# A change to a kernel

A Trainium2 kernel in raw Bass. Each change is traced through the code before it is run; then its result is given, and at the end why.

## The inputs

From the reference program:

~~~python
D_MODEL = 1024
BATCH = 1
SEQ = 512
DEPTH = 2
D_MIX = D_MODEL
D_CONV = D_MIX // 2
CONV_WIDTH = 31
CONV_PAD = CONV_WIDTH // 2
HEAD_DIM = 64
N_Q_HEADS = (D_MIX - D_CONV) // HEAD_DIM
N_KV_HEADS = 2
GQA_GROUP = N_Q_HEADS // N_KV_HEADS
D_ATTN = N_Q_HEADS * HEAD_DIM
D_KV = N_KV_HEADS * HEAD_DIM
D_IN = 2 * D_CONV + D_ATTN + 2 * D_KV
WINDOW = 128
BLOCK = 128
D_FF = 2816
EPS = 1e-6
kernel_name = "hybrid_conformer_conv_swa_alibi_macaron"
_drawn_inputs = setup_inputs
def setup_inputs(seed: int = 0) -> dict:
    key = jax.random.key(seed)
    ks = jax.random.split(key, 24)
    f32 = jnp.float32
    def nrm(k, shape, scale):
        return jax.random.normal(k, shape, f32) * scale
    def gain(k, shape):
        return 1.0 + 0.02 * jax.random.normal(k, shape, f32)
    return {
        "x": jax.random.normal(ks[0], (BATCH, SEQ, D_MODEL), f32),
        "ffn1_norm": gain(ks[1], (DEPTH, D_MODEL)),
        "ffn1_w_gate": nrm(ks[2], (DEPTH, D_MODEL, D_FF), D_MODEL ** -0.5),
        "ffn1_w_up": nrm(ks[3], (DEPTH, D_MODEL, D_FF), D_MODEL ** -0.5),
        "ffn1_w_down": nrm(ks[4], (DEPTH, D_FF, D_MODEL), D_FF ** -0.5),
        "mix_norm": gain(ks[5], (DEPTH, D_MODEL)),
        "w_in": nrm(ks[6], (DEPTH, D_MODEL, D_IN), D_MODEL ** -0.5),
        "conv_w": nrm(ks[7], (DEPTH, CONV_WIDTH, D_CONV), CONV_WIDTH ** -0.5),
        "conv_b": nrm(ks[8], (DEPTH, D_CONV), 0.01),
        "conv_ln_g": gain(ks[9], (DEPTH, D_CONV)),
        "conv_ln_b": nrm(ks[10], (DEPTH, D_CONV), 0.01),
        "attn_sink": nrm(ks[11], (DEPTH, N_Q_HEADS), 0.5),
        "out_norm_conv": gain(ks[12], (DEPTH, D_CONV)),
        "out_norm_attn": gain(ks[13], (DEPTH, D_ATTN)),
        "w_out": nrm(ks[14], (DEPTH, D_MIX, D_MODEL), D_MIX ** -0.5),
        "ffn2_norm": gain(ks[15], (DEPTH, D_MODEL)),
        "ffn2_w_gate": nrm(ks[16], (DEPTH, D_MODEL, D_FF), D_MODEL ** -0.5),
        "ffn2_w_up": nrm(ks[17], (DEPTH, D_MODEL, D_FF), D_MODEL ** -0.5),
        "ffn2_w_down": nrm(ks[18], (DEPTH, D_FF, D_MODEL), D_FF ** -0.5),
        "final_norm": gain(ks[19], (D_MODEL,)),
    }
def setup_inputs(seed=0):
    import zlib
    import numpy as np
    out = dict(_drawn_inputs(seed))
    spreads = {}
    factors = {'ffn1_norm': 4.496,
     'conv_b': 3.895,
     'conv_ln_g': 12.707,
     'conv_ln_b': 27.69,
     'out_norm_conv': 18.704,
     'out_norm_attn': 16.702,
     'ffn2_norm': 7.03,
     'final_norm': 8.002}
    for name, (base, spread) in spreads.items():
        noise = np.random.default_rng([zlib.crc32(name.encode()), seed]).standard_normal(out[name].shape)
        drawn = base * np.exp(spread * noise) if base else spread * noise
        out[name] = __import__('jax').numpy.asarray(drawn.astype(out[name].dtype))
    for name, factor in factors.items():
        out[name] = (out[name] * factor).astype(out[name].dtype)
    return out
~~~

## The kernel

This version passes the check below. Parts that the changes do not touch are left out, as marked.

~~~python
import math
from contextlib import ExitStack
import numpy as np
import concourse.bass as bass
from concourse import mybir
P = 128
D_MODEL, SEQ, DEPTH, D_FF = 1024, 512, 2, 2816
D_CONV, CONV_WIDTH, HEAD_DIM = 512, 31, 64
N_Q_HEADS, N_KV_HEADS = 8, 2
GROUP = N_Q_HEADS // N_KV_HEADS
CONV_PAD = CONV_WIDTH // 2
EPS = 1e-6
MASKED = 1e30
ND = D_MODEL // P
NF = D_FF // P
NC = D_CONV // P
NB = SEQ // P
RING = 4
LINE = 64
BANKS = 4
DOWN = (6, 6, 5, 5)
assert sum(DOWN) == NF
IN_TILES = ["g0", "a0", "g1", "a1", "g2", "a2", "g3", "a3", "k", "q0", "q1", "q2", "q3", "v"]
# ... lines 24 to 29 stand in the diff
FFN_TURNS, MIX_TURNS = 2 * NF, 24
LAYER_TURNS = 2 * FFN_TURNS + MIX_TURNS
OUT_A_TURN, OUT_C_TURN = 16, 24
SCALED = [t for t, name in enumerate(IN_TILES) if name[0] in "gkq"]
assert LAYER_SLOTS % RING == 0 and LAYER_TURNS % BANKS == 0
STATS = ["ffn1", "mix", "mean", "var", "attn", "conv", "ffn2"]
ROOTS = ["ffn1", "mix", "var", "attn", "conv", "ffn2"]
BY_TOKEN = ["var", "attn", "conv"]
G_MIX, G_FFN2, G_NEXT = 0, 8, 16
CONV_W = 24
CONV_B = CONV_W + NC * CONV_WIDTH
LN_G, LN_B, G_CONV, G_ATTN = CONV_B + 4, CONV_B + 8, CONV_B + 12, CONV_B + 16
SINK = CONV_B + 20
N_PAR = SINK + N_Q_HEADS
# ... lines 44 to 48 left out
def keys_of(b):
    first = max(0, b - 1)
# ... lines 51 to 56 left out
UNITS = [(g, c) for g in range(N_GROUPS) for c in range(GROUP)]
LEAD = 3 * GROUP
# ... lines 59 to 65 left out
def attention_turns():
    turns = [("scores", *unit) for unit in UNITS[:LEAD]]
# ... lines 68 to 95 left out
def encoder(nc, xT, first_gain, params, w_gu, w_down, w_in, w_out, out):
    with ExitStack() as ctx:
        def sb(name, shape, dt=F32, stack=ctx, align=32):
            return stack.enter_context(nc.sbuf_tensor(name, shape, dt, align_bytes=align))
        def sem(name):
            return ctx.enter_context(nc.semaphore(name))
        zero = sb("zero", [P, 1])
        std_token = sb("std_token", [P, NB])
        rstd_token = sb("rstd_token", [P, 2, NB])
        q_scale = sb("q_scale", [P, NC])
        eps = sb("eps", [P, 1])
        gain0 = sb("gain0", [P, ND])
        par = sb("par", [P, N_PAR])
# ... lines 109 to 117 left out
        xs_hi = sb("xs_hi", [P, ND, SEQ], F32R)
        xs_lo = sb("xs_lo", [P, ND, SEQ], F32R)
# ... lines 120 to 122 left out
        work = sb("work", [P, BANKS, SEQ])
        sq = sb("sq", [P, SEQ])
        sq_sum = sb("sq_sum", [P, SEQ])
        pool_taps = sb("pool_taps", [P, SEQ])
        std = sb("std", [P, SEQ])
        rstd = sb("rstd", [P, SEQ])
        dist = sb("dist", [P, 3 * P])
        ident = sb("ident", [P, P])
# ... lines 131 to 154 left out
        LN_BANK = [6, 3, 6, 2]
# ... lines 156 to 158 left out
        with ExitStack() as region:
            result = sb("result", [P, ND, SEQ], F32, region)
# ... lines 161 to 163 left out
        bank = [ctx.enter_context(nc.psum_tensor(f"bank{i}", [P, SEQ], F32)) for i in range(8)]
        side_bank = bank[7]
# ... lines 166 to 173 left out
        hi_made = sem("hi_made")
        split = sem("split")
        used = sem("used")
# ... lines 177 to 183 left out
        x_summed = sem("x_summed")
        x_kept = sem("x_kept")
        x_half = sem("x_half")
        x_hi_made = sem("x_hi_made")
        x_split = sem("x_split")
# ... lines 189 to 191 left out
        spread = sem("spread")
        rstd_copied = sem("rstd_copied")
        squared = sem("squared")
        sq_added = sem("sq_added")
# ... lines 196 to 200 left out
        small_made = sem("small_made")
# ... lines 202 to 229 left out
        y_hi_made = sem("y_hi_made")
        y_split = sem("y_split")
        y_squared = sem("y_squared")
        centred = sem("centred")
        ln_scaled = sem("ln_scaled")
# ... lines 235 to 240 stand in the diff
        def turn_no(l, n):
            return l * LAYER_TURNS + n
        def stat_no(l, name):
            return l * len(STATS) + STATS.index(name)
        def root_no(l, name):
            return l * len(ROOTS) + ROOTS.index(name)
        def spread_no(l, name):
            return l * len(BY_TOKEN) + BY_TOKEN.index(name)
        def scaled_no(l, t):
            return l * len(SCALED) + SCALED.index(t)
        def prep_no(l, which):
            return l * 3 + which
# ... lines 253 to 256 left out
        FFNS = [(0, 0, 0, 0, "ffn1"), (FFN_SLOTS + MIX_SLOTS, FFN_TURNS + MIX_TURNS, NF, 2, "ffn2")]
        MIX_S, MIX_T = FFN_SLOTS, FFN_TURNS
        stat_bank = {"ffn1": side_bank, "mix": side_bank, "ffn2": side_bank, "attn": side_bank, "mean": bank[3], "var": bank[2], "conv": bank[3]}
# ... lines 260 to 265 left out
        V_SLOT = BANKS - 1
        block = ctx.enter_context(nc.Block())
        @block.sync
        def _(sp):
            def load(l, n, r, src, width):
                sp.wait_ge(split, slot_no(l, n) + 1)
                sp.dma_start(stage[:, r, 0:width], src).then_inc(landed[r], 16)
            def ffn_loads(l, which, base):
                with sp.Fori(0, 2 * NF // RING) as i:
                    for j in range(RING):
                        src = w_gu[bass.ds(l, 1), which, bass.ds(i * RING + j, 1)]
                        load(l, base + i * RING + j, j, src.rearrange("o t p n -> p (o t n)"), 8 * P)
                if which == 0:
                    sp.wait_ge(x_split, prep_no(l, 0) * ND + ND)
                    sp.dma_start(par[:], params[bass.ds(l, 1)].rearrange("o p n -> p (o n)")).then_inc(par_landed, 16)
                with sp.Fori(0, ND) as m:
                    at = 0
                    for j, count in enumerate(DOWN):
                        src = w_down[bass.ds(l, 1), which, bass.ds(m, 1), :, at:at + count * P]
                        load(l, base + 2 * NF + m * 4 + j, j, src.rearrange("o t p n -> p (o t n)"), count * P)
                        at += count * P
            with sp.Fori(0, DEPTH) as l:
                ffn_loads(l, 0, 0)
                for s, (t, *half) in enumerate(IN_SLOTS):
                    width = 4 * P if half else 8 * P
                    start = 4 * P * half[0] if half else 0
                    src = w_in[bass.ds(l, 1), t, :, start:start + width].rearrange("o p n -> p (o n)")
                    load(l, MIX_S + s, s % RING, src, width)
                for s in range(8):
                    src = w_out[bass.ds(l, 1), s].rearrange("o p n -> p (o n)")
# ... lines 296 to 303 stand in the diff
        def _(pool):
            pool.sem_inc(split, 1)
            nc.gpsimd.iota(dist_int[:], pattern=[[-1, 3 * P]], base=P, channel_multiplier=1).then_inc(consts_p, 1)
            nc.gpsimd.memset(ident[:], 0.0).then_inc(consts_p, 1)
            pool.wait_ge(consts_p, 2)
            nc.gpsimd.affine_select(out=ident[:], in_=ident[:], compare_op=ALU.not_equal, fill=1.0, base=0,
                                    pattern=[[-1, P]], channel_multiplier=1).then_inc(consts_p, 1)
            pool.wait_ge(consts_v, 3)
            nc.gpsimd.affine_select(out=dist[:], in_=dist[:], compare_op=ALU.is_ge, fill=MASKED, base=0,
                                    pattern=[[1, 3 * P]], channel_multiplier=-1).then_inc(consts_p, 1)
            pool.wait_ge(consts_p, 4)
            nc.gpsimd.affine_select(out=dist[:], in_=dist[:], compare_op=ALU.is_ge, fill=MASKED, base=2 * P,
                                    pattern=[[-1, 3 * P]], channel_multiplier=1).then_inc(consts_p, 1)
            def low(l, n, r):
                pool.wait_ge(hi_made, slot_no(l, n) + 1)
                nc.gpsimd.tensor_tensor(w_lo[:, r, :], stage[:, r, :], w_hi[:, r, :].bitcast(F32),
                                        ALU.subtract).then_inc(split, 1)
            def add_square(prep, m, first=False, of=sq):
                pool.wait_ge(squared, prep * ND + m + 1)
                if not first:
                    pool.wait_ge(sq_added, prep * ND + m)
                start = zero[:, 0:1].to_broadcast([P, SEQ])
                nc.gpsimd.tensor_tensor(sq_sum[:], start if first else sq_sum[:], of[:],
                                        ALU.add).then_inc(sq_added, 1)
            def ffn_steps(l, base, next_prep, last):
                with pool.Fori(0, NF // 2) as i:
                    for j in range(4):
                        low(l, base + i * 4 + j + RING, j)
                at = base + 2 * NF
                for j in range(4):
                    low(l, at + RING + j, j)
                add_square(next_prep, 0, first=True)
                with pool.Fori(1, ND - 1) as m:
                    for j in range(4):
                        low(l, at + m * 4 + RING + j, j)
                    add_square(next_prep, m)
                if not last:
                    for j in range(4):
                        low(l, at + ND * 4 + j, j)
                    add_square(next_prep, ND - 1)
            pool.wait_ge(small_made, 1)
            pool.wait_ge(x_landed[2], 16)
            pool.sem_inc(split, RING - 1)
            with pool.Fori(0, DEPTH) as l:
# ... lines 348 to 417 left out
                for s in range(4):
                    low(l, MIX_S + 16 + s + RING, s % RING)
                    for m in (2 * s, 2 * s + 1):
                        pool.wait_ge(evicted, turn_no(l, MIX_T + OUT_A_TURN + m) + 1 + BANKS)
                        nc.gpsimd.tensor_tensor(x[:, m, :], x[:, m, :], work[:, m % BANKS, :],
                                                ALU.add).then_inc(x_half, 1)
                for s in range(4):
                    for m in (2 * s, 2 * s + 1):
# ... lines 426 to 431 stand in the diff
                act.wait_ge(landed[r], uses * 16 + 16)
                act.wait_ge(used, slot_no(l, n) + 1)
                nc.scalar.activation(w_hi[:, r, :], stage[:, r, :], ACT.Copy).then_inc(hi_made, 1)
            def uses_of(l, n, r):
                return l * (LAYER_SLOTS // RING) + n
            def root(l, name, by_token=False):
                act.wait_ge(stat_made, stat_no(l, name) + 1)
                act.wait_ge(rstd_made, root_no(l, name) + 1)
                to, source = (std_token[:], stat_bank[name][:, 0:NB]) if by_token else (std[:], stat_bank[name][:])
                count = D_CONV if name in ("attn", "var", "conv") else D_MODEL
                nc.scalar.activation(to, source, ACT.Sqrt, bias=eps[:], scale=1.0 / count).then_inc(std_made, 1)
            def ffn_steps(l, base, turns, name, last):
                root(l, name)
                with act.Fori(0, NF // 2) as i:
                    for j in range(2):
                        f = i * 2 + j
                        high(l, base + f * 2 + RING, 2 * j, uses_of(l, base // RING + 1 + i, 0))
                        act.wait_ge(evicted, turn_no(l, turns + f * 2) + 1 + BANKS)
                        nc.scalar.activation(work[:, 2 * j, :], work[:, 2 * j, :], ACT.Silu).then_inc(silu_made, 1)
                        high(l, base + f * 2 + 1 + RING, 2 * j + 1, uses_of(l, base // RING + 1 + i, 0))
                at = base + 2 * NF
                def down(m):
                    for j in range(4):
                        high(l, at + m * 4 + RING + j, j, uses_of(l, at // RING + 1 + m, 0))
                with act.Fori(0, ND - 1) as m:
                    down(m)
                if not last:
                    down(ND - 1)
# ... lines 460 to 463 left out
            act.wait_ge(small_made, 1)
            nc.scalar.activation(std_token[:, 0:1], zero[:], ACT.Copy).then_inc(table_loaded, 1)
            act.wait_ge(gain_landed, 16)
            for m in range(ND):
                if m % 2 == 0:
                    act.wait_ge(x_landed[m // 2], 16)
                if m >= len(FIRST_BANKS):
                    act.wait_ge(x_split, m - len(FIRST_BANKS) + 1)
                nc.scalar.activation(gained_bank(m)[:], x[:, m, :], ACT.Copy,
                                     scale=gain0[:, m:m + 1]).then_inc(x_gained, 1)
                if m >= BY_VECTOR:
                    act.wait_ge(x_gained, m + 1)
                    nc.scalar.activation(xs_hi[:, m, :], gained_bank(m)[:], ACT.Copy).then_inc(x_high, 1)
                if m == 1:
                    high(0, 0, 0, 0)
                elif m == 5:
# ... lines 480 to 490 stand in the diff
                def tile_ready(t):
                    act.wait_ge(evicted, turn_no(l, MIX_T + t) + 1 + BANKS)
                def scaled_ready(t):
                    act.wait_ge(scaled, scaled_no(l, t) + 1)
                def gate_tanh(t):
                    scaled_ready(t)
                    nc.scalar.activation(in_bank(t)[:], in_bank(t)[:], ACT.Tanh, scale=0.5).then_inc(tanh_made, 1)
                def high_qk(t, hi):
                    scaled_ready(t)
                    nc.scalar.activation(hi, in_bank(t)[:], ACT.Copy).then_inc(qk_hi, 1)
                def high_k(t):
                    scaled_ready(t)
                    for kv in range(N_KV_HEADS):
                        rows = slice(HEAD_DIM * kv, HEAD_DIM * (kv + 1))
                        nc.scalar.activation(k_hi[rows, kv, :], in_bank(t)[rows, :], ACT.Copy).then_inc(qk_hi, 1)
# ... lines 506 to 517 left out
                def keep_factors(b):
# ... lines 519 to 521 left out
                    nc.scalar.activation(token_factors[:], att_bank("spread", b, 0)[:], ACT.Copy).then_inc(factors_kept, 1)
                def products(first, count):
                    for n in range(first, first + count):
# ... lines 525 to 530 left out
                        to = y_conv[:, c, :] if t == 0 else product[add % 3][:]
                        nc.scalar.activation(to, glu[:, c, V_TAPS + t:V_TAPS + t + SEQ], ACT.Copy,
                                             scale=par[:, at:at + 1]).then_inc(tap_product, 1)
                def keep_turned(g, c):
# ... lines 535 to 539 left out
                    nc.scalar.activation(pt[:, g % 2, 0:n, c, :], src, ACT.Copy).then_inc(pt_made, 1)
# ... lines 541 to 575 left out
                def high_attention(c, half):
                    at = slice(half * SEQ // 2, (half + 1) * SEQ // 2)
                    nc.scalar.activation(xs_hi[:, c, at], y_attn[:, c, at], ACT.Copy,
                                         scale=par[:, G_ATTN + c:G_ATTN + c + 1]).then_inc(y_hi_made, 1)
# ... lines 580 to 603 left out
                for c in range(NC):
                    nc.scalar.activation(squares[:, c, :], y_attn[:, c, :], ACT.Square).then_inc(y_squared, 1)
                def activate_channels(c):
                    to = bank[LN_BANK[c]][:]
# ... lines 608 to 610 left out
                    nc.scalar.activation(to, y_conv[:, c, :], ACT.Silu,
                                         bias=par[:, LN_B + c:LN_B + c + 1],
                                         scale=par[:, LN_G + c:LN_G + c + 1]).then_inc(ln_silu, 1)
                    act.wait_ge(ln_silu, l * NC + c + 1)
                    nc.scalar.activation(y_hi[:, c, :], to, ACT.Copy,
                                         scale=par[:, G_CONV + c:G_CONV + c + 1]).then_inc(y_hi_made, 1)
                def square_results(c):
                    nc.scalar.activation(glu[:, c, CONV_PAD:CONV_PAD + SEQ], bank[LN_BANK[c]][:],
                                         ACT.Square).then_inc(y_squared, 1)
# ... lines 620 to 628 left out
                for m in range(ND):
                    act.wait_ge(x_made, l * ND + m + 1)
                    new_x = in_bank(m)[:]
                    nc.scalar.activation(x[:, m, :], new_x, ACT.Copy).then_inc(x_copied, 1)
                    nc.scalar.activation(xs_hi[:, m, :], new_x, ACT.Copy,
                                         scale=par[:, G_FFN2 + m:G_FFN2 + m + 1]).then_inc(x_hi_made, 1)
                    act.wait_ge(sq_added, prep_no(l, 2) * ND + max(m - 1, 0))
                    act.wait_ge(x_copied, l * ND + m + 1)
                    nc.scalar.activation(x_square[m % 2][:], x[:, m, :], ACT.Square).then_inc(squared, 1)
# ... lines 638 to 644 stand in the diff
            dve.sem_inc(rstd_made, 1)
            nc.vector.memset(ones[:], 1.0).then_inc(consts_v, 1)
            dve.wait_ge(consts_p, 1)
            nc.vector.tensor_copy(dist[:], dist_int[:]).then_inc(consts_v, 1)
            dve.wait_ge(consts_v, 2)
            nc.vector.tensor_scalar(dist_neg[:], dist[:], -1.0, None, ALU.mult)
            nc.vector.memset(eps[:], EPS)
            nc.vector.memset(zero[:], 0.0)
# ... lines 653 to 656 left out
            dve.drain().then_inc(small_made, 1)
            dve.wait_ge(small_made, 1)
            nc.vector.tensor_tensor(dist[:], dist[:], dist_neg[:], ALU.max).then_inc(consts_v, 1)
            def split_x(prep, m, gain, gain_at):
                dve.wait_ge(x_hi_made, prep * ND + m + 1)
                nc.vector.scalar_tensor_tensor(chunk(xs_lo, m), chunk(x, m), column(gain, gain_at + m),
                                               chunk(xs_hi, m).bitcast(F32), ALU.mult,
                                               ALU.subtract).then_inc(x_split, 1)
            def recip(l, name):
                dve.wait_ge(std_made, root_no(l, name) + 1)
                nc.vector.reciprocal(rstd[:], std[:]).then_inc(rstd_made, 1)
            def rstd_ready(l, name):
                dve.wait_ge(rstd_made, root_no(l, name) + 2)
            def token_recip(l, name):
                dve.wait_ge(std_made, root_no(l, name) + 1)
                nc.vector.reciprocal(rstd_token[:, int(name != "var"), :], std_token[:]).then_inc(rstd_made, 1)
            def take_rstd(copy, spread_value, name):
                dve.wait_ge(spread, spread_value)
                nc.vector.tensor_copy(rstd[:], stat_bank[name][:]).then_inc(rstd_copied, 1)
                dve.wait_ge(rstd_copied, copy + 1)
            def tile_summed(l, slot):
                dve.wait_ge(used, slot_no(l, slot) + 1 + RING)
            def scale_tile(b, w, inc=1):
# ... lines 680 to 686 stand in the diff
                    for j in range(2):
                        f = i * 2 + j
                        h_no = l * 2 * NF + h_base + f
                        for part in (2 * j, 2 * j + 1):
                            tile_summed(l, base + i * 4 + part)
                            scale_tile(part, part)
                        own(l, turns + f * 2 + 1)
                        dve.wait_ge(silu_made, h_no + 1)
                        nc.vector.tensor_tensor(work[:, 2 * j + 1, :], work[:, 2 * j, :], work[:, 2 * j + 1, :],
                                                ALU.mult).then_inc(h_made, 1)
                        dve.wait_ge(h_made, h_no + 1)
                        nc.vector.tensor_scalar(chunk(h_hi, f), work[:, 2 * j + 1, :], 1.0, None,
                                                ALU.mult).then_inc(h_hi_made, 1)
                        dve.wait_ge(h_hi_made, h_no + 1)
                        nc.vector.tensor_tensor(chunk(h_lo, f), work[:, 2 * j + 1, :], chunk(h_hi, f).bitcast(F32),
                                                ALU.subtract).then_inc(h_split, 1)
                dve.wait_ge(par_landed, l * 16 + 16)
                for m in range(ND):
                    new_x, no = bank[m % BANKS][:], (2 * l + h_base // NF) * ND + m + 1
                    tile_summed(l, base + 2 * NF + m * 4 + 3)
# ... lines 707 to 713 stand in the diff
                    dve.wait_ge(sq_added, prep * ND + m)
                    nc.vector.tensor_tensor(sq[:], new_x, x[:, m, :], ALU.mult).then_inc(squared, 1)
                    dve.wait_ge(x_hi_made, prep * ND + m + 1)
                    nc.vector.scalar_tensor_tensor(xs_lo[:, m, :], new_x, par[:, gain_at + m:gain_at + m + 1],
                                                   xs_hi[:, m, :].bitcast(F32), ALU.mult,
                                                   ALU.subtract).then_inc(x_split, 1)
            def high_x(m, gain, gain_at):
                nc.vector.tensor_scalar(chunk(xs_hi, m), chunk(x, m), column(gain, gain_at + m), None,
                                        ALU.mult).then_inc(x_hi_made, 1)
            for m in range(ND):
                if m < BY_VECTOR:
                    dve.wait_ge(x_gained, m + 1)
                    nc.vector.tensor_copy(xs_hi[:, m, :], gained_bank(m)[:]).then_inc(x_hi_made, 1)
# ... lines 727 to 729 left out
                nc.vector.tensor_tensor(xs_lo[:, m, :], gained_bank(m)[:], xs_hi[:, m, :].bitcast(F32),
                                        ALU.subtract).then_inc(x_split, 1)
            dve.sem_inc(x_hi_made, ND - BY_VECTOR)
            for m in range(1, ND - 1):
                dve.wait_ge(squared, m + 1)
                if m > 1:
# ... lines 736 to 742 stand in the diff
                def in_summed(t):
                    tile_summed(l, MIX_S + (t if t < 12 else 13 + 2 * (t - 12)))
                def out_summed(slot, m):
                    if m % 2:
                        tile_summed(l, MIX_S + slot + m // 2)
                    else:
                        dve.wait_ge(half_used, l * ND + (slot - 16) + m // 2 + 1)
                def own_tile(t):
                    own(l, turn(t))
                def scale_in_place(t):
                    in_summed(t)
                    to = in_bank(t)[:]
                    if IN_TILES[t][0] == "q":
                        c = int(IN_TILES[t][1])
                        nc.vector.scalar_tensor_tensor(to, to, q_scale[:, c:c + 1], rstd[:], ALU.mult,
                                                       ALU.mult).then_inc(scaled, 1)
                    else:
                        nc.vector.tensor_tensor(to, to, rstd[:], ALU.mult).then_inc(scaled, 1)
                def open_gate(t):
                    dve.wait_ge(tanh_made, l * NC + t // 2 + 1)
                    nc.vector.scalar_tensor_tensor(gate_scale[:], in_bank(t)[:], 1.0, rstd[:], ALU.add,
                                                   ALU.mult).then_inc(evicted, 1)
                def gated(t):
                    in_summed(t)
                    own_tile(t - 1)
                    nc.vector.scalar_tensor_tensor(glu[:, t // 2, CONV_PAD:CONV_PAD + SEQ], in_bank(t)[:], 0.5,
                                                   gate_scale[:], ALU.mult, ALU.mult).then_inc(evicted, 1)
# ... lines 770 to 779 left out
                def taps(first, count):
                    for n in range(first, first + count):
                        c, t = V_ORDER[n]
                        to = conv_bank[c % 2][:]
# ... lines 784 to 792 left out
                        else:
                            dve.wait_ge(tapped, l * NC * V_TAPS + V_NO[c, t - 1] + 1)
                            nc.vector.scalar_tensor_tensor(to, h, w, to, ALU.mult, ALU.add).then_inc(tapped, 1)
# ... lines 796 to 800 left out
                def bias_scores(g, c, first_tap=0, n_taps=0):
                    b, kv = divmod(g, 2)
                    first, n = keys_of(b)
# ... lines 804 to 921 left out
                def out_a(m):
# ... lines 923 to 925 left out
                    nc.vector.tensor_tensor(work[:, m % BANKS, :], in_bank(m)[:], rstd[:],
                                            ALU.mult).then_inc(evicted, 1)
                def scale_channels(c):
                    dve.wait_ge(y_squared, l * 3 * NC + c + 1)
                    nc.vector.tensor_tensor(y_conv[:, c, :], y_conv[:, c, :], stat_bank["var"][:],
                                            ALU.mult).then_inc(ln_scaled, 1)
# ... lines 932 to 943 left out
                dve.wait_ge(spread, spread_no(l, "var") + 1)
# ... lines 945 to 965 left out
                own(l, turn(OUT_A_TURN + ND - 1))
                token_recip(l, "conv")
                take_rstd(2 * l + 1, spread_no(l, "conv") + 1, "conv")
                def split_new_x(m):
                    dve.wait_ge(x_hi_made, prep_no(l, 2) * ND + m + 1)
                    nc.vector.scalar_tensor_tensor(xs_lo[:, m, :], in_bank(m)[:], par[:, G_FFN2 + m:G_FFN2 + m + 1],
                                                   xs_hi[:, m, :].bitcast(F32), ALU.mult,
                                                   ALU.subtract).then_inc(x_split, 1)
                for m in range(ND):
                    out_summed(20, m)
                    nc.vector.tensor_tensor(in_bank(m)[:], in_bank(m)[:], rstd[:], ALU.mult).then_inc(out_scaled, 1)
                    dve.wait_ge(x_half, l * ND + m + 1)
                    dve.wait_ge(out_scaled, l * ND + m + 1)
                    nc.vector.tensor_tensor(in_bank(m)[:], in_bank(m)[:], x[:, m, :], ALU.add).then_inc(x_made, 1)
# ... lines 980 to 989 stand in the diff
        def _(pe):
            pe.sem_inc(used, RING)
            def triple(to, wh, wl, mh, ml, first, last):
                nc.tensor.matmul(to, wh, mh, start=first, stop=False)
                nc.tensor.matmul(to, wh, ml, start=False, stop=False)
                return nc.tensor.matmul(to, wl, mh, start=False, stop=last)
            def weights(r, i):
                at = slice(i * P, (i + 1) * P)
                return w_hi[:, r, at], w_lo[:, r, at]
            def take(l, n):
                pe.wait_ge(split, slot_no(l, n) + 1 + RING)
            def open_bank(l, turn):
                pe.wait_ge(evicted, turn_no(l, turn) + 1)
            def statistic(name, of):
                nc.tensor.matmul(stat_bank[name][:], ones[:], of, start=True, stop=True).then_inc(stat_made, 1)
            def x_statistic(l, name):
                pe.wait_ge(sq_added, l * 3 * ND + {"ffn1": ND, "mix": 2 * ND, "ffn2": 3 * ND}[name])
                statistic(name, sq_sum[:])
            def sum_tokens(to, of):
                for b in range(NB):
                    last = nc.tensor.matmul(to[:, b:b + 1], of[:, b * P:(b + 1) * P], ones[:, 0:1],
                                            start=True, stop=True)
                last.then_inc(stat_made, 1)
            def spread_factors(l, name):
                pe.wait_ge(rstd_made, root_no(l, name) + 2)
                to, factors = stat_bank[name], rstd_token[:, int(name != "var"), :]
                for b in range(NB):
                    last = nc.tensor.matmul(to[:, b * P:(b + 1) * P], factors[:, b:b + 1].to_broadcast([P, P]),
                                            ident[:], start=True, stop=True)
                last.then_inc(spread, 1)
            def model_tile(l, n, r, turn, b, prep=None, part=(0, ND), between=None):
                first, end = part
                take(l, n)
                if first == 0:
                    open_bank(l, turn)
                    if prep is not None:
                        pe.wait_ge(x_split, prep * ND + BANKS + 1)
                for k in range(first, end):
                    if prep is not None:
                        pe.wait_ge(x_split, prep * ND + k + 1)
                    last = triple(bank[b][:], *weights(r, k - first), xs_hi[:, k, :], xs_lo[:, k, :], k == 0,
                                  k == ND - 1)
                    if k == end - 1:
# ... lines 1033 to 1057 stand in the diff
                for m in range(ND):
                    if m < BANKS:
                        open_bank(l, turns + 2 * NF + m)
                    else:
                        pe.wait_ge(x_split, next_prep * ND + m - BANKS + 1)
                    f = 0
                    for n, count in enumerate(DOWN):
                        take(l, base + 2 * NF + m * 4 + n)
                        pe.wait_ge(h_split, l * 2 * NF + h_base + f + count)
                        for k in range(count):
                            last = triple(bank[m % BANKS][:], *weights(n, k), h_hi[:, f, :], h_lo[:, f, :], f == 0,
                                          f == NF - 1)
                            f += 1
                        last.then_inc(used, 1)
            pe.wait_ge(consts_v, 1)
            pe.wait_ge(consts_p, 3)
            for l in range(DEPTH):
                ffn_steps(l, 0, 0, 0, prep_no(l, 0), "ffn1", prep_no(l, 1))
                def in_tile(t, between=None):
                    model_tile(l, MIX_S + t, t % RING, MIX_T + t, IN_BANKS[t % BANKS], prep_no(l, 1) if t == 0 else None,
                               between=between)
                def half_tile(t, half):
                    s = 12 + 2 * (t - 12) + half
                    model_tile(l, MIX_S + s, s % RING, MIX_T + t, IN_BANKS[t % BANKS], part=(4 * half, 4 * half + 4))
                def tile_taken(t):
                    pe.wait_ge(evicted, turn_no(l, MIX_T + t) + 1 + BANKS)
# ... lines 1084 to 1092 left out
                def scores(g, c):
                    b, kv = divmod(g, 2)
                    first, n = keys_of(b)
                    k = ATT["scores", g, c]
                    q, keys = slice(b * P, (b + 1) * P), slice(first * P, (first + n) * P)
                    to = att_bank("scores", g, c)[:, 0:n * P]
# ... lines 1099 to 1104 left out
                def turn_weights(g, c):
# ... lines 1106 to 1109 left out
                    for i in range(n):
                        last = nc.tensor.transpose(att_bank("turned", g, c)[:, i * P:(i + 1) * P],
                                                   probs[g % PROBS][:, c, i * P:(i + 1) * P], ident[:])
                    last.then_inc(turned, 1)
                def weigh_values(g):
                    b, kv = divmod(g, 2)
                    first, n = keys_of(b)
# ... lines 1117 to 1119 left out
                    for i in range(n):
                        last = nc.tensor.matmul(side_bank[:], v[:, first + i, kv, :],
# ... lines 1122 to 1124 left out
                def spread_denominators(b):
                    pe.wait_ge(r_widened, (l * NB + b + 1) * N_KV_HEADS)
                    bank_taken(ATT["spread", b, 0])
                    for c in range(GROUP):
                        last = nc.tensor.matmul(att_bank("spread", b, 0)[:, c * P:(c + 1) * P],
# ... lines 1130 to 1132 left out
                def out_tile(first_slot, m, hi, lo, done, between):
                    s = first_slot + m // 2
                    for c in range(NC):
                        if m == 0:
                            pe.wait_ge(y_split, l * 3 * NC + done + c + 1)
                        last = triple(in_bank(m)[:], *weights(s % RING, 4 * (m % 2) + c),
# ... lines 1139 to 1143 left out
                def attention_tiles(between):
                    take(l, MIX_S + 16)
                    for half in range(2):
                        at = slice(half * SEQ // 2, (half + 1) * SEQ // 2)
                        for m in range(2):
                            if half == 0:
                                open_bank(l, MIX_T + OUT_A_TURN + m)
                            for c in range(NC):
                                if m == 0:
                                    pe.wait_ge(y_split, l * 3 * NC + half * NC + c + 1)
                                last = triple(in_bank(m)[:, at], *weights(16 % RING, 4 * m + c),
# ... lines 1155 to 1204 left out
                for b in range(NB):
                    last = nc.tensor.transpose(side_bank[:, b * P:(b + 1) * P], work[:, V_SLOT, b * P:(b + 1) * P],
                                               ident[:])
                last.then_inc(v_turned, 1)
# ... lines 1209 to 1223 left out
                attention_tiles({(2, 1): attention_statistic, (3, 0): lambda: spread_factors(l, "attn")})
                channel_tiles({(0, 1): conv_statistic, (1, 2): lambda: spread_factors(l, "conv")})
                pe.wait_ge(x_split, prep_no(l, 2) * ND + ND - 2)
                ffn_steps(l, FFN_SLOTS + MIX_SLOTS, FFN_TURNS + MIX_TURNS, NF, prep_no(l, 2), "ffn2", prep_no(l, 3))
            for of in (sq_sum, sq):
# ... lines 1229 to 1239 stand in the diff
def tiles_of(w, n_out):
    *lead, k, n = w.shape
    w = w.reshape(*lead, k // P, P, n // n_out, n_out)
    d = len(lead)
    w = w.transpose(*range(d), d + 2, d + 1, d, d + 3)
    return w.reshape(*lead, n // n_out, P, k // P * n_out)
def heads_paired(v, axis):
# ... lines 1247 to 1249 left out
def kernel(**inputs):
# ... lines 1251 to 1254 left out
    conv_w = a["conv_w"].transpose(0, 2, 1).reshape(DEPTH, NC, P, CONV_WIDTH).transpose(0, 2, 1, 3)
    params = np.concatenate([
        by_partition(a["mix_norm"]), by_partition(a["ffn2_norm"]), by_partition(next_norm),
        conv_w.reshape(DEPTH, P, NC * CONV_WIDTH), by_partition(a["conv_b"]), by_partition(a["conv_ln_g"]),
# ... lines 1259 to 1292 left out
~~~

## The check

Each version is built for the chip and then run in the instruction-level simulator with its race detector on. The run must end, and the outputs must be finite and agree with the reference within bounds. A version can fail by a data race, a semaphore race, a deadlock, NaN or inf, wrong values, a read of memory that it has not written, or a refusal by the build. The simulator fills memory that was never written with NaN and refuses most reads of bytes that still belong to an earlier tile. The race detector takes semaphore waits and drains, with what follows from them, as order. Queue order serves between TensorE's matmuls and transposes, except in the row-tile case below; on another engine it does not order a compute instruction's write after an earlier compute instruction's read, whatever the distance. It also counts as data races, when nothing orders them, two engines on one PSUM bank and 32-partition quadrant, reads included; two matmuls from different row tiles of one tiling mode into one bank and quadrant; and two Pool instructions in which different Q7 cores both read or both write the same 16 partitions, the cores being counted from each operand's start partition. A wait on an engine's compute instruction covers its earlier compute instructions. Most reads of SBUF or PSUM bytes last written under another tensor's name are refused, padding included.

## Change 1, to the kernel above

~~~diff
--- before.py
+++ after.py
@@ -24,6 +24,9 @@
 IN_SLOTS = [(t,) for t in range(12)] + [(12, 0), (12, 1), (13, 0), (13, 1)]
 IN_BANKS = [0, 1, 4, 5]
 FIRST_BANKS = [4, 5, 6, 7, 1, 2, 3]
+ZERO_AHEAD, ZERO_BETWEEN = 16, 2
+ZERO_SQUARE, ZERO_ROOT = 3, 1
+BY_POOL = 2
 BY_VECTOR = 6
 FFN_SLOTS, MIX_SLOTS = 2 * NF + 4 * ND, 24
 LAYER_SLOTS = 2 * FFN_SLOTS + MIX_SLOTS
@@ -235,6 +238,10 @@
         ln_silu = sem("ln_silu")
         neg_sink_made = sem("neg_sink_made")
         result_v = sem("result_v")
+        result_p = sem("result_p")
+        x_weighted = sem("x_weighted")
+        root_ready = sem("root_ready")
+        factors_copied = sem("factors_copied")
         stored = sem("stored")
         def slot_no(l, n):
             return l * LAYER_SLOTS + n
@@ -296,8 +303,11 @@
                     load(l, MIX_S + 16 + s, s % RING, src, 8 * P)
                 ffn_loads(l, 1, FFN_SLOTS + MIX_SLOTS)
             out_v = out.rearrange("(k p) n -> p k n", p=P)
-            for m in range(ND):
-                sp.wait_ge(result_v, m + 1)
+            for m in (2, 3, 4, 0, 5, 6, 1, 7):
+                if m < BY_POOL:
+                    sp.wait_ge(result_p, m + 1)
+                else:
+                    sp.wait_ge(result_v, m - BY_POOL + 1)
                 sp.dma_start(out_v[:, m, :], result[:, m, :]).then_inc(stored, 16)
             sp.wait_ge(stored, 16 * ND)
         @block.gpsimd
@@ -426,6 +436,10 @@
                         add_square(prep_no(l, 2), m, first=m == 0, of=x_square[m % 2])
                     low(l, MIX_S + 20 + s + RING, s % RING)
                 ffn_steps(l, FFN_SLOTS + MIX_SLOTS, prep_no(l, 3), last=True)
+            pool.wait_ge(x_weighted, BY_POOL)
+            pool.wait_ge(factors_copied, 1)
+            for m in range(BY_POOL):
+                nc.gpsimd.tensor_tensor(result[:, m, :], work[:, m, :], std[:], ALU.mult).then_inc(result_p, 1)
         @block.scalar
         def _(act):
             def high(l, n, r, uses):
@@ -480,11 +494,13 @@
                     high(0, 1, 1, 0)
             for l in range(DEPTH):
                 for j in range(0 if l else 2, RING):
-                    high(l, j, j, uses_of(l, 0, 0))
+                    if l or j < RING - 1:
+                        high(l, j, j, uses_of(l, 0, 0))
                 if l == 0:
                     for m in range(ND):
                         to = x_squares[:, m, :] if m < ND - 1 else sq[:]
                         nc.scalar.activation(to, x[:, m, :], ACT.Square).then_inc(squared, 1)
+                    high(0, RING - 1, RING - 1, 0)
                 ffn_steps(l, 0, 0, "ffn1", last=False)
                 def mix_high(s):
                     high(l, MIX_S + s + RING, s % RING, uses_of(l, (MIX_S + s) // RING + 1, 0))
@@ -638,7 +654,19 @@
                     if m % 2:
                         mix_high(20 + m // 2)
                 ffn_steps(l, FFN_SLOTS + MIX_SLOTS, FFN_TURNS + MIX_TURNS, "ffn2", last=True)
+            summed = (DEPTH * 2 - 1) * ND
+            for m in range(BY_POOL):
+                act.wait_ge(x_kept, summed + m + 1)
+                nc.scalar.activation(work[:, m, :], x[:, m, :], ACT.Copy,
+                                     scale=par[:, G_NEXT + m:G_NEXT + m + 1]).then_inc(x_weighted, 1)
+            nc.scalar.activation(std[:, 0:1], eps[:], ACT.Sqrt).then_inc(root_ready, 1)
+            act.wait_ge(x_summed, summed + ND)
+            act.wait_ge(sq_added, (DEPTH * 3 + 1) * ND - 1)
+            nc.scalar.activation(sq[:], bank[(ND - 1) % BANKS][:], ACT.Square).then_inc(squared, 1)
             root(DEPTH, "ffn1", by_token=True)
+            act.wait_ge(spread, spread_no(DEPTH, "var") + 1)
+            act.wait_ge(root_ready, 1)
+            nc.scalar.activation(std[:], side_bank[:], ACT.Copy).then_inc(factors_copied, 1)
         @block.vector
         def _(dve):
             dve.sem_inc(evicted, BANKS)
@@ -680,7 +708,7 @@
                 nc.vector.tensor_tensor(work[:, w, :], bank[b][:], rstd[:], ALU.mult).then_inc(evicted, inc)
             def own(l, turn):
                 dve.wait_ge(evicted, turn_no(l, turn) + 1 + BANKS)
-            def ffn_steps(l, base, turns, h_base, prep, name, gain_at):
+            def ffn_steps(l, base, turns, h_base, prep, name, gain_at, last=False):
                 recip(l, name)
                 with dve.Fori(0, NF // 2) as i:
                     rstd_ready(l, name)
@@ -707,7 +735,15 @@
                     nc.vector.scalar_tensor_tensor(new_x, new_x, 0.5, x[:, m, :], ALU.mult,
                                                    ALU.add).then_inc(x_summed, 1)
                     dve.wait_ge(x_summed, no)
+                    if last and m == ND - 1:
+                        dve.wait_ge(squared, prep * ND + ND)
                     nc.vector.tensor_copy(x[:, m, :], new_x).then_inc(x_kept, 1)
+                    if last:
+                        if m < ND - 1:
+                            dve.wait_ge(x_kept, no)
+                            dve.wait_ge(sq_added, prep * ND + m)
+                            nc.vector.tensor_tensor(sq[:], new_x, x[:, m, :], ALU.mult).then_inc(squared, 1)
+                        continue
                     nc.vector.tensor_scalar(xs_hi[:, m, :], new_x, par[:, gain_at + m:gain_at + m + 1], None,
                                             ALU.mult).then_inc(x_hi_made, 1)
                     dve.wait_ge(x_kept, no)
@@ -736,7 +772,7 @@
                     dve.wait_ge(sq_added, m)
                 nc.vector.tensor_tensor(sq_sum[:], x_squares[:, 0, :] if m == 1 else sq_sum[:], x_squares[:, m, :],
                                         ALU.add).then_inc(sq_added, 2 if m == 1 else 1)
-            with dve.Fori(0, DEPTH) as l:
+            for l in range(DEPTH):
                 ffn_steps(l, 0, 0, 0, prep_no(l, 1), "ffn1", G_MIX)
                 def turn(t):
                     return MIX_T + t
@@ -980,10 +1016,12 @@
                     if m:
                         split_new_x(m - 1)
                 split_new_x(ND - 1)
-                ffn_steps(l, FFN_SLOTS + MIX_SLOTS, FFN_TURNS + MIX_TURNS, NF, prep_no(l, 3), "ffn2", G_NEXT)
+                ffn_steps(l, FFN_SLOTS + MIX_SLOTS, FFN_TURNS + MIX_TURNS, NF, prep_no(l, 3), "ffn2", G_NEXT,
+                          last=l == DEPTH - 1)
             token_recip(DEPTH, "ffn1")
+            dve.wait_ge(x_kept, DEPTH * 2 * ND)
             dve.wait_ge(spread, spread_no(DEPTH, "var") + 1)
-            for m in range(ND):
+            for m in range(BY_POOL, ND):
                 nc.vector.scalar_tensor_tensor(result[:, m, :], x[:, m, :], par[:, G_NEXT + m:G_NEXT + m + 1],
                                                side_bank[:], ALU.mult, ALU.mult).then_inc(result_v, 1)
         @block.tensor
@@ -1033,25 +1071,42 @@
                         last.then_inc(used, 1)
                     if between and k in between:
                         between[k]()
-            def first_tile(turn):
+            def add_zeros(to, count, start):
+                for n in range(count):
+                    nc.tensor.matmul(to[:, 0:P], zero[:].to_broadcast([P, P]), ident[:], start=start, stop=start)
+            def first_tiles(turn):
+                def high_part(j, k):
+                    wh = weights(j, k)[0]
+                    nc.tensor.matmul(bank[j][:], wh, xs_hi[:, k, :], start=k == 0, stop=False)
+                    nc.tensor.matmul(bank[j][:], wh, xs_lo[:, k, :], start=False, stop=False)
                 open_bank(0, turn)
+                pe.wait_ge(small_made, 1)
+                add_zeros(bank[0], ZERO_AHEAD, True)
                 pe.wait_ge(hi_made, 1)
                 for k in range(ND):
-                    wh = weights(0, k)[0]
                     pe.wait_ge(x_split, k + 1)
-                    nc.tensor.matmul(bank[0][:], wh, xs_hi[:, k, :], start=k == 0, stop=False)
-                    nc.tensor.matmul(bank[0][:], wh, xs_lo[:, k, :], start=False, stop=False)
-                take(0, 0)
-                for k in range(ND):
-                    last = nc.tensor.matmul(bank[0][:], weights(0, k)[1], xs_hi[:, k, :], start=False, stop=k == ND - 1)
-                last.then_inc(used, 1)
+                    high_part(0, k)
+                    if k < ND // 2:
+                        add_zeros(bank[0], ZERO_BETWEEN, False)
+                    if k == ND // 2:
+                        open_bank(0, turn + 1)
+                        pe.wait_ge(hi_made, 2)
+                    if k >= ND // 2:
+                        high_part(1, 2 * k - ND)
+                        high_part(1, 2 * k - ND + 1)
+                for j in range(2):
+                    take(0, j)
+                    for k in range(ND):
+                        last = nc.tensor.matmul(bank[j][:], weights(j, k)[1], xs_hi[:, k, :], start=False,
+                                                stop=k == ND - 1)
+                    last.then_inc(used, 1)
             def ffn_steps(l, base, turns, h_base, prep, name, next_prep):
                 first = l == 0 and name == "ffn1"
                 if first:
-                    first_tile(turns)
-                for j in range(int(first), 4):
+                    first_tiles(turns)
+                for j in range(2 * int(first), 4):
                     model_tile(l, base + j, j, turns + j, j, prep if j == 0 else None,
-                               between={3: lambda: x_statistic(l, name)} if j == 2 else None)
+                               between={6 if first else 3: lambda: x_statistic(l, name)} if j == 2 else None)
                 with pe.Fori(1, NF // 2) as i:
                     for j in range(4):
                         model_tile(l, base + i * 4 + j, j, turns + i * 4 + j, j)
@@ -1229,11 +1284,13 @@
                 if of is sq_sum:
                     pe.wait_ge(sq_added, (DEPTH * 3 + 1) * ND - 1)
                 else:
+                    add_zeros(bank[0], ZERO_SQUARE, True)
                     pe.wait_ge(squared, (DEPTH * 3 + 1) * ND)
                 for b in range(NB):
                     last = nc.tensor.matmul(side_bank[:, b:b + 1], of[:, b * P:(b + 1) * P], ones[:, 0:1],
                                             start=of is sq_sum and b == 0, stop=of is sq and b == NB - 1)
             last.then_inc(stat_made, 1)
+            add_zeros(bank[0], ZERO_ROOT, True)
             spread_factors(DEPTH, "ffn1")
 def by_partition(v):
     return v.reshape(v.shape[0], -1, P).transpose(0, 2, 1)
~~~

### Trace

**Step 1. Inventory, in diff order.**
- Constants: `ZERO_AHEAD, ZERO_BETWEEN = 16, 2`, `ZERO_SQUARE, ZERO_ROOT = 3, 1`, `BY_POOL = 2`.
- Four new semaphores: `result_p`, `x_weighted`, `root_ready`, `factors_copied`.
- SP stores: order (2,3,4,0,5,6,1,7), with chunks 0 and 1 on `result_p` and the others on `result_v`.
- Pool tail: `result[:, 0..1]` from `work` times `std`.
- ACT head: `high` for slot 3 moves behind the eight squares.
- ACT tail: gains into `work[:, 0..1]`, a dummy Sqrt into `std[:, 0:1]`, the last square from bank 3 into `sq`, a copy of `side_bank` into `std`.
- DVE `ffn_steps`: a `last` flag. It adds waits, keeps the square for m<7, then `continue`.
- DVE layer loop: Fori becomes Python `range`.
- DVE tail: results only for chunks 2..7.
- PE start: `add_zeros` and `first_tiles`, banks 0 and 1; the statistic moves to k=6 of tile 2.
- PE tail: zero matmuls into bank 0 columns 0..127.

**Step 2. Stores.** Does every `result` chunk get a matching count? Pool gives `result_p` 1, 2 for m=0, 1. DVE gives `result_v` 1..6 for m=2..7. SP waits `m - BY_POOL + 1`: m=2 needs 1, m=7 needs 6. The eight stores sum to 128 = `16 * ND`. Counts agree.

**Step 3. ACT head reordering.** Could the later slot 3 block something? `hi_made` still rises slot by slot: slots 0 and 1 inside the gain loop, slot 2, the squares, slot 3. Slot 3 needs `used >= 4`, met by `pe.sem_inc(used, RING)`, and its landing, whose load waits `split >= 4`, met by 1 + 3. The squares carry no wait. The statistic in tile 2 needs `sq_added >= 8`; DVE supplies 2+1+1+1+1+1 = 7. The printed lines leave out the supplier of the eighth, but whether it sits before or after the slot 3 `low`, ACT reaches both without PE's help.

**Step 4. `first_tiles`, bank 0.** Who writes `zero` and `ident` first? `zero` is a DVE memset closed by `dve.drain().then_inc(small_made, 1)`, and PE waits `small_made` 1. `ident` is behind `pe.wait_ge(consts_p, 3)`. A [P,1] broadcast as stationary gives [128,128], output 128 columns, all fp32. The 16 start=True matmuls precede the k=0 start=True, which clears the bank's written-bits again. The middle ones use start=False after a full-width write, so they add 0·ident to columns already set. Sum unchanged. Bank 0 is not in `FIRST_BANKS`, so no gain write meets it.

**Step 5. `first_tiles`, bank 1.** `FIRST_BANKS[4]` is 1, so ACT writes chunk 4 there and DVE reads it. Does PE wait? At k=4 `x_split >= 5` has passed, and the fifth increment is DVE's subtraction of chunk 4. Then `open_bank(0, 1)` asks `evicted >= 2`, with 4 preset. `hi_made >= 2` comes from ACT at m=5, which needs nothing from PE. Parts: k=4 → 0,1; k=5 → 2,3; k=6 → 4,5; k=7 → 6,7, all at or below k, so already split. The low parts wait `split >= 5`, then `>= 6`, and give `used` 5, 6 in slot order. The statistic writes bank 7, where chunk 3 was, after `x_split >= 8`. No conflict remains.

**Step 6. DVE loop as Python range.** l becomes 0, 1, and all numbering helpers are plain arithmetic. ACT and PE already use Python loops over l. `last=l == DEPTH - 1` is now a real bool. Nothing printed needs a register l.

**Step 7. DVE in the last ffn2: l=1, `h_base` = NF, `prep` = `prep_no(1, 3)` = 6.**
For m=0, `no` = (2+1)·8+1 = 25. The sum gives `x_summed` 25, the copy gives `x_kept` 25, the square gives `squared` 49; then `continue`. The lines below it are skipped: the `x_hi_made` increment, the wait on it, and the one ending in `.then_inc(x_split, 1)`. So in this ffn `x_split` gets no increment for any m.

Who waits on the removed increments? PE's down loop, which the diff leaves untouched:

`if m < BANKS: open_bank(l, turns + 2 * NF + m)`
`else: pe.wait_ge(x_split, next_prep * ND + m - BANKS + 1)`

The call passes `prep_no(l, 3)`, which is 6 for l=1. At m=4 the wait is `x_split >= 48 + 0 + 1 = 49`; at m=7 it is 52.

**Step 8. Value of `x_split` then.** Is there surplus? Prep 0: 8 from the start loop. Preps 1 and 4: 8 each from ffn1. Preps 2 and 5: 8 each from `split_new_x`. Prep 3: 8 from ffn2 of l=0, where `last` is False. Total 48. A hidden preset is contradicted by use: `pe.wait_ge(x_split, k + 1)` guards each first chunk, and SP's `prep_no(l, 0) * ND + ND` uses the same numbering. No printed instruction of ACT, Pool or DVE raises it after 48 in the last ffn2. The new ACT tail raises `x_weighted`, `root_ready`, `squared`, `factors_copied`; none is `x_split`.

**Step 9. Consequence.** PE finishes down tiles m=0..3 and stops at m=4. DVE finishes m=0..3 (`x_kept` 28) and at m=4 stands at `tile_summed`, waiting for a `used` count PE cannot give. ACT passes `x_kept >= 26` and stops at `x_summed >= 32`. Pool waits for hi parts already issued, then for `squared` beyond 52. SP waits `result_v` 1. No engine left can raise `x_split`. This holds on every schedule.

**Step 10. Remaining tail, briefly.** ACT's read of bank 3 after `x_summed >= 32` would be kept from DVE's copy by DVE's wait `squared >= 56`. ACT's write of `sq` would follow `sq_added >= 55`. ACT's writes of `work[:, 0..1]` follow `x_kept` 25 and 26, which come after DVE's last h products. The `std[:, 0:1]` write follows the last reciprocal of `std`. The bank 0 zeros would follow `sq_added >= 55`, past DVE's m=4 reads. These are sound but mostly lie behind the stop.

**Step 11. Weighing.** No earlier race or build refusal shows up in the start-up changes: bank 1 is closed by `x_split >= 5` and `zero` by `small_made`. The one certain fault is PE's wait for `x_split` 49, whose producer the `continue` removed. The forecast is a deadlock in the last feed-forward's down projection, at output tile 4.

Verdict before the run: it deadlocks (chance of passing: 4 in 100).

### Result

The version deadlocked.

~~~text
DeadlockException: Deadlock detected!
simulate(): machine quiescent with 9 timeline(s) still parked — deadlock:
  The program has branches, so an instruction said to be still to come may never run.
  Core 0: PE is stuck at I-9658 (EventSemaphore, just before kernel.py:1031): x_split (Sem127) is 48 and must be >= 49. Everything found on this core that adds to it has run; DVE I-4351 (TensorScalarPtr, kernel.py:1007) is the last in program order.
  Core 0: ACT is stuck at I-2677 (Activation, kernel.py:448): used (Sem115) is 340 and must be >= 341. PE I-9676 (Matmult, kernel.py:1033) would add 1, but comes 18 instructions after I-9658, where PE is stuck; 15 more instructions would add to it.
  Core 0: DVE is stuck at I-4456 (TensorScalarPtr, kernel.py:735): used (Sem115) is 340 and must be >= 344. PE I-9676 (Matmult, kernel.py:1033) would add 1, but comes 18 instructions after I-9658, where PE is stuck; 15 more instructions would add to it.
  Core 0: PL is stuck at I-1302 (TensorTensor, kernel.py:329): hi_made (Sem113) is 340 and must be >= 341. ACT I-2677 (Activation, kernel.py:448) adds 1 on each pass of its loop, and ACT is stuck in that loop at I-2677; 3 more instructions would add to it.
  Core 0: SP is stuck at I-10043 (FusedRegOps, just before kernel.py:279): split (Sem114) is 344 and must be >= 345. 
~~~

## Trying a fix

Steps 7 to 9 found it: PE waits for `x_split` 49, DVE's `continue` leaves 48. A repair must signal bank release; `squared` 49 to 52 follows DVE's last read. Separately, ACT and DVE both read `side_bank` after `spread`, a bank collision, so DVE needs `factors_copied`.

~~~diff
--- before.py
+++ after.py
@@ -1021,4 +1021,5 @@
             token_recip(DEPTH, "ffn1")
             dve.wait_ge(x_kept, DEPTH * 2 * ND)
+            dve.wait_ge(factors_copied, 1)
             dve.wait_ge(spread, spread_no(DEPTH, "var") + 1)
             for m in range(BY_POOL, ND):
@@ -1115,5 +1116,6 @@
                         open_bank(l, turns + 2 * NF + m)
                     else:
-                        pe.wait_ge(x_split, next_prep * ND + m - BANKS + 1)
+                        freed = squared if l == DEPTH - 1 and name == "ffn2" else x_split
+                        pe.wait_ge(freed, next_prep * ND + m - BANKS + 1)
                     f = 0
                     for n, count in enumerate(DOWN):
~~~

DVE raises `squared` to 49..52 after its last reads of banks 0..3, without needing the tiles PE then writes, so PE proceeds. The final increment to 56 comes from ACT after `sq_added` 55, hence ordered. `token_recip` precedes DVE's new wait on `factors_copied`, so no cycle forms. The remaining risk is a fault in the tail that the deadlock hid, such as a left-out overlay of `result` or `work`. Chance of passing: 86 in 100.

The patched version passed the check.

The run confirms that the deadlock is gone and the whole check passes; nothing was run on a chip. The patch cures the fault. The `factors_copied` wait, which no run tested alone, orders all six DVE results behind ACT's copy; all six read `side_bank`, so none of them may overlap that copy. Making ACT's copy wait for `result_v` 6 would also separate the two `side_bank` readers, in the opposite order. The overlays that the forecast feared raised no error.

## Why change 1 failed

A wait for a count needs increments that still run. The rule comes from the code and the message. Before the change, every m ended in the `xs_lo` instruction, which read `new_x` before it raised `x_split`, so that count also told PE that a bank was free. The Trainium skill's hang guide lists unsatisfiable semaphore waits as a cause of hangs, so a chip would hang too (not run).

The trace in hindsight. The forecast was right. Steps 7 and 8 decided it, and the message confirms their 48 against 49.

Step 9 is false on three victims. "ACT passes `x_kept >= 26` and stops at `x_summed >= 32`": ACT never leaves `down(4)`, where slot 340 needs `used` 341 and has 340. Pool "waits for hi parts already issued, then for `squared` beyond 52": it waits for `hi_made` 341, never issued. "SP waits `result_v` 1": SP is still loading, at slot 344, with `split` 344 of 345.

Step 10 passed over one pair. ACT's copy and DVE's results both read `side_bank` after the same `spread` wait, and no printed line orders them, which the check's bank rule counts as a race. The patched version orders them, but no run got that far without the added wait, so no message shows this race.

To carry over. When a change removes instructions, or skips them on some pass, list each semaphore they incremented and compare every remaining wait on it, on all engines, with the count that can still be reached without passing that wait, including waits that use the count as a sign that a PSUM bank is free.
